# A change to a kernel

A Trainium2 kernel in Tile for eight cores. Each change is traced through the code before it is run; then its result is given, and at the end why.

## The inputs

From the reference program:

~~~python
D_MODEL = 1024
BATCH = 1
SEQ = 1024
DEPTH = 1
CHUNK = 64
CONV_WIDTH = 512
CONV_GROUPS = 8
CONV_TAPS = 3
N_HEADS = 8
HEAD_DIM = 64
ATTN_WIDTH = N_HEADS * HEAD_DIM
D_FF = 4 * D_MODEL
Q_BLOCK = 128
N_MOD = 6
EPS = 1e-6
IN_COLS = 3 * CONV_WIDTH + 3 * ATTN_WIDTH + 2 * D_MODEL
kernel_name = "hybrid_shortconv_stickbreaking_block"
_drawn_inputs = setup_float32
def setup_float32(seed: int = 0) -> dict:
    key = jax.random.key(0)
    ks = jax.random.split(key, 16)
    f32 = jnp.float32
    L, D = DEPTH, D_MODEL
    def nrm(k, shape, fan_in):
        return jax.random.normal(k, shape, f32) * (fan_in ** -0.5)
    def gain(k):
        return 1.0 + 0.05 * jax.random.normal(k, (L, D), f32)
    return {
        "x": jax.random.normal(ks[0], (BATCH, SEQ, D), f32),
        "c": jax.random.normal(ks[1], (BATCH, D), f32),
        "w_ada": nrm(ks[2], (L, D, N_MOD * D), D) * 0.5,
        "b_ada": 0.01 * jax.random.normal(ks[3], (L, N_MOD * D), f32),
        "g_pre_mix": gain(ks[4]),
        "g_post_mix": gain(ks[5]),
        "g_pre_mlp": gain(ks[6]),
        "g_post_mlp": gain(ks[7]),
        "w_in": nrm(ks[8], (L, D, IN_COLS), D),
        "conv_w": nrm(ks[9], (L, CONV_TAPS, CONV_WIDTH), CONV_TAPS),
        "w_proj_conv": nrm(ks[10], (L, CONV_WIDTH, D), CONV_WIDTH),
        "w_proj_attn": nrm(ks[11], (L, ATTN_WIDTH, D), ATTN_WIDTH),
        "w_out": nrm(ks[12], (L, D, D), D),
        "w_mlp_in": nrm(ks[13], (L, D, D_FF), D),
        "w_mlp_out": nrm(ks[14], (L, D_FF, D), D_FF),
    }
def setup_float32(seed=0):
    import zlib
    import numpy as np
    out = dict(_drawn_inputs(seed))
    spreads = {}
    factors = {'b_ada': 3.55, 'g_post_mlp': 2.777}
    for name, (base, spread) in spreads.items():
        noise = np.random.default_rng([zlib.crc32(name.encode()), seed]).standard_normal(out[name].shape)
        drawn = base * np.exp(spread * noise) if base else spread * noise
        out[name] = __import__('jax').numpy.asarray(drawn.astype(out[name].dtype))
    for name, factor in factors.items():
        out[name] = (out[name] * factor).astype(out[name].dtype)
    return out
def setup_inputs():
    return {k: jnp.asarray(v).astype(jnp.bfloat16) for k, v in setup_float32(0).items()}
~~~

## The kernel

This version passes the check below. Parts that the changes do not touch are left out, as marked.

~~~python
from contextlib import ExitStack
import numpy as np
from concourse import mybir, bass
import concourse.tile as tile
from concourse.libnrt import PhysicalAddress, get_dma_mask_from_physical, logical_to_physical_core_id
ACT = mybir.ActivationFunctionType
ALU = mybir.AluOpType
AX = mybir.AxisListType
BF = mybir.dt.bfloat16
F32 = mybir.dt.float32
ET = mybir.EngineType
G8 = [list(range(8))]
SH = ("core_a", "core_b", "hbm")
EPS = 1e-6
NEG = 30000.0
# ... lines 16 to 18 left out
        "w_ada": (None, SH, None),
        "c": (None, SH),
        "conv_w": (None, None, SH),
    }
def _consts():
    j = np.arange(128)[:, None]
    m = np.arange(128)[None, :]
    ident = (j == m).astype(np.float32)
    ntri = -(j >= m).astype(np.float32)
    nones = -np.ones((128, 128), np.float32)
    mask = np.where(j >= m, -NEG, 0.0).astype(np.float32)
    return np.concatenate([ident, ntri, nones, mask], axis=1).astype(mybir.dt.np(BF))
def _parity():
    r = np.arange(8)[:, None] % 2
    return np.repeat(r, 128, axis=1).astype(np.float32).astype(mybir.dt.np(BF))
def kernel(tc, ins, outs):
    nc = tc.nc
    x_in = ins["x"][0]
    out = outs[0][0]
    pid = nc.partition_id()
    es = ExitStack()
    with es:
        sb = es.enter_context(tc.sbuf_pool(name="sb", bufs=1))
        ps = es.enter_context(tc.psum_pool(name="ps", bufs=1))
        es1 = ExitStack()
        s1 = es1.enter_context(tc.sbuf_pool(name="s1", bufs=1))
        es.enter_context(tc.manual_schedule(engines={ET.PE, ET.Activation, ET.DVE, ET.Pool, ET.SP}))
        def mm_tile(name):
            return ps.tile([128, 512], F32, name=name, tag="mm", bufs=2)
        def zz_tile(name):
            return ps.tile([128, 512], F32, name=name, tag="zz", bufs=4)
        def tp_tile(name):
            return ps.tile([128, 8, 128], BF, name=name, tag="tp", bufs=1)
        def acc_tile(name):
            return ps.tile([128, 512], F32, name=name, tag="acc", bufs=1)
        def small(name, n=1, dt=F32):
            return sb.tile([128, n], dt, name=name)
        xr = sb.tile([128, 1024], BF, name="xr")
        nc.sync.dma_start(out=xr[:], in_=x_in)
        cT = small("cT", 1, BF)
        nc.scalar.dma_start(out=cT[:], in_=ins["c"][:, :].rearrange("b p -> p b"))
        wada = s1.tile([128, 6144], BF, name="wada")
        wa_in = ins["w_ada"][0]
        nc.scalar.dma_start(out=wada[:, 0:2048], in_=wa_in[:, 0:2048])
        cst = sb.tile([128, 512], BF, name="cst")
        ctab = nc.inline_tensor(_consts(), name="consts_tab")
        ptab = nc.inline_tensor(_parity(), name="parity_tab")
        nc.sync.dma_start(out=cst[:], in_=ctab[:])
        ident = cst[:, 0:128]
        ntri = cst[:, 128:256]
        nones = cst[:, 256:384]
        maskb = cst[:, 384:512]
        prm = s1.tile([128, 128], BF, name="prm")
        nc.vector.memset(prm[:], 0.0)
        prm2 = s1.tile([128, 128], BF, name="prm2")
        nc.vector.memset(prm2[:], 0.0)
        w_in = ins["w_in"][0]
        wraw = s1.tile([128, 8, 640], BF, name="wraw")
        gates = []
        def wcol(s):
            d = nc.sync.dma_start(out=wraw[:, :, 64 * s:64 * s + 64], in_=w_in[:, bass.ds(pid * 64 + 512 * s, 64)].rearrange("(k p) n -> p k n", p=128))
            while gates:
                after(d, gates.pop(), "gate")
        wcol(3)
        nc.sync.dma_start(out=prm[0:48, :], in_=ins["b_ada"][0].rearrange("(j p) -> j p", p=128))
        nc.sync.dma_start(out=prm[48:56, :], in_=ins["g_pre_mix"][0].rearrange("(j p) -> j p", p=128))
        wcol(4)
        wcol(2)
        wcol(5)
        chain = []
        def hold():
            gates.append(nc.gpsimd.nop())
        def after(d, inst, why):
            tc.add_manual_dep(d.ins, inst.ins.name, mybir.DependencyInfo(mybir.DependencyClass.Sync, mybir.DependencyReason.DATA), reason=why)
        def bulk(dst, src):
            d = nc.sync.dma_start(out=dst, in_=src)
            while gates:
                after(d, gates.pop(), "gate")
            if len(chain) >= 2:
                after(d, chain[-2], "throttle")
# ... lines 99 to 108 stand in the diff
        hTb = s1.tile([128, 8, 4, 128], BF, name="hTb")
        tG = sb.tile([128, 8, 2, 128], BF, name="tG")
# ... lines 111 to 126 stand in the diff
        xp = tp_tile("xp")
        xT = s1.tile([128, 8, 128], BF, name="xT")
        for k in range(8):
            nc.tensor.transpose(xp[:, k, :], xh[:, k * 128:(k + 1) * 128], ident)
        nc.vector.tensor_copy(xT[:, 0:4, :], xp[:, 0:4, :])
        nc.scalar.copy(xT[:, 4:8, :], xp[:, 4:8, :])
        msA = small("msA", 16)
        nc.vector.tensor_copy(msA[:], mpA[:, 0:16])
        prmT_ps = mm_tile("prmT_ps")
        nc.tensor.matmul(prmT_ps[:, 0:128], lhsT=prm[:], rhs=ident, start=True, stop=True)
        prmT = small("prmT", 128)
        nc.vector.tensor_copy(prmT[:], prmT_ps[:, 0:128])
        cs = ExitStack()
        cc = cs.enter_context(tc.collective(replica_groups=G8, shared_outs=[mgA[:], hTa[:], hTb[:], mgB[:], tG[:], Ec[:], Ea[:]], sems=7))
        sA, sXa, sXb, sB, sC, sAt, sG = cc.sems
        iA = cc.remote_dma_broadcast_einops(mgA[:], msA[:], remote_sem=sA, repeat="R p f -> S p R f")
        iXa = cc.remote_dma_broadcast_einops(hTa[:].rearrange("p r k t -> p r (k t)"), xT[:, 0:4, :].rearrange("p k t -> p (k t)"), remote_sem=sXa, repeat="R p f -> S p R f")
        iXb = cc.remote_dma_broadcast_einops(hTb[:].rearrange("p r k t -> p r (k t)"), xT[:, 4:8, :].rearrange("p k t -> p (k t)"), remote_sem=sXb, repeat="R p f -> S p R f")
        hold()
        cc.wait_inc(sA, iA, acquire=[mgA[:]])
        keep_warm(12)
        def mod_sum(mg, lo, n, nm):
            md = small("md" + nm, n)
            nc.vector.tensor_reduce(md[:], mg[:].rearrange("p r j -> p j r"), axis=AX.X, op=ALU.add)
            nc.vector.tensor_tensor(md[:], md[:], prmT[:, lo:lo + n], ALU.add)
            return md
        md1 = mod_sum(mgA, 0, 16, "a")
        gs1 = small("gs1", 8)
        nc.vector.scalar_tensor_tensor(gs1[:], md1[:, 8:16], 1.0, prmT[:, 48:56], ALU.add, ALU.mult)
        sh1 = small("sh1", 8, BF)
        nc.vector.tensor_copy(sh1[:], md1[:, 0:8])
# ... lines 158 to 166 stand in the diff
            wscale(k, 128, 384, act=(k % 4 == 2))
        dsp = small("dsp")
        nc.scalar.activation(dsp[:], mhalf[:], ACT.Softplus)
        wcol(0)
        wcol(1)
        nc.sync.dma_start(out=wraw[:, :, 384:640], in_=w_in[:, bass.ds(pid * 256 + 3072, 256)].rearrange("(k p) n -> p k n", p=128))
        nc.sync.dma_start(out=prm2[0:8, :], in_=ins["g_pre_mlp"][0].rearrange("(j p) -> j p", p=128))
        nc.sync.dma_start(out=prm2[8:16, :], in_=ins["g_post_mix"][0].rearrange("(j p) -> j p", p=128))
        nc.sync.dma_start(out=prm2[16:24, :], in_=ins["g_post_mlp"][0].rearrange("(j p) -> j p", p=128))
        for i in range(2):
            nc.sync.dma_start(out=prm2[32:35, 64 * i:64 * i + 64], in_=ins["conv_w"][0])
        nc.sync.dma_start(out=prm2[36:37, :], in_=ptab[bass.ds(pid, 1), :])
        bulk(wada[:, 2048:4096], wa_in[:, 2048:4096])
        bulk(wada[:, 4096:6144], wa_in[:, 4096:6144])
        wpc = sb.tile([128, 4, 1024], BF, name="wpc")
        wpa = sb.tile([128, 4, 1024], BF, name="wpa")
        wo = sb.tile([128, 8, 1024], BF, name="wo")
        for dst, nm in ((wpc, "w_proj_conv"), (wpa, "w_proj_attn")):
            for h in range(2):
                bulk(dst[:, 2 * h:2 * h + 2, :], ins[nm][0][256 * h:256 * (h + 1), :].rearrange("(s p) n -> p s n", p=128))
        for h in range(4):
            bulk(wo[:, 2 * h:2 * h + 2, :], ins["w_out"][0][256 * h:256 * (h + 1), :].rearrange("(k p) n -> p k n", p=128))
        w1 = ins["w_mlp_in"][0]
        w2 = ins["w_mlp_out"][0]
        NG = 8
        wis, wos = [], []
        def load_group(g, pool, bufs):
            a = pool.tile([128, 8, 512], BF, name="wi", tag="w8", bufs=bufs)
            b = pool.tile([128, 4, 1024], BF, name="wmo", tag="w8", bufs=bufs)
            for h in range(2):
                bulk(a[:, 4 * h:4 * h + 4, :], w1[512 * h:512 * (h + 1), g * 512:(g + 1) * 512].rearrange("(k p) n -> p k n", p=128))
            for h in range(2):
                bulk(b[:, 2 * h:2 * h + 2, :], w2[g * 512 + 256 * h:g * 512 + 256 * (h + 1), :].rearrange("(k p) n -> p k n", p=128))
            wis.append(a)
# ... lines 201 to 215 stand in the diff
        def proj(p, g, c, ks):
            for k in ks:
                nc.tensor.matmul(p[:], lhsT=wt[:, k, g * 128:(g + 1) * 128], rhs=hx(k, c), start=(k == 0), stop=(k == 7))
        qT = s1.tile([64, 1024], BF, name="qT")
        kT = s1.tile([64, 1024], BF, name="kT")
        vT = s1.tile([128, 1024], BF, name="vT")
        vN = s1.tile([128, 8, 128], BF, name="vN")
        bS = s1.tile([128, 512], BF, name="bS")
        uS = s1.tile([128, 1024], BF, name="uS")
        vc = s1.tile([128, 514], BF, name="vc")
        nc.vector.memset(vc[0:64, 0:2], 0.0)
        H = [slice(0, 512), slice(512, 1024)]
# ... lines 228 to 238 stand in the diff
            nc.vector.tensor_scalar(vT[64:128, H[c]], p2[c][64:128, :], bias[64:128, 2:3], None, ALU.add)
        for c in range(2):
            proj(p1[c], 1, c, range(4, 8))
            nc.scalar.activation(qT[:, H[c]], p1[c][64:128, :], ACT.Identity, bias=bq[64:128, :], scale=0.125)
            proj(p2[c], 2, c, range(4, 8))
            nc.vector.tensor_scalar(kT[:, H[c]], p2[c][0:64, :], bias[0:64, 2:3], None, ALU.add)
# ... lines 245 to 275 stand in the diff
                nc.tensor.matmul(mpB[:, j:j + 1], lhsT=wada[:, (16 + j) * 128:(17 + j) * 128], rhs=cT[:], start=True, stop=True)
            nc.vector.tensor_copy(msB[:], mpB[:, 0:32])
            incs["B"] = cc.remote_dma_broadcast_einops(mgB[:], msB[:], remote_sem=sB, repeat="R p f -> S p R f")
            cc.wait_inc(sB, incs["B"], acquire=[mgB[:]])
        p0 = [None, None]
# ... lines 281 to 295 stand in the diff
            yb = s1.tile([128, 512], BF, name="yb")
            nc.vector.tensor_scalar(ya[:], vc[:, 2:514], prmT2[:, 34:35], None, ALU.mult)
            nc.vector.scalar_tensor_tensor(yb[:], vc[:, 1:513], prmT2[:, 33:34], ya[:], ALU.mult, ALU.add)
            nc.vector.scalar_tensor_tensor(ya[:], vc[:, 0:512], prmT2[:, 32:33], yb[:], ALU.mult, ALU.add)
            nc.vector.tensor_tensor(yb[:], ya[:], bS[:], ALU.mult)
            for c in range(2):
                P = slice(64 * c, 64 * c + 64)
                nc.vector.tensor_scalar(oC[0:64, H[c]], yb[P, :], m_even[P, :], None, ALU.mult)
# ... lines 304 to 313 stand in the diff
                if n == 0:
                    pgs[c, i] = mm_tile("pg")
                proj(pgs[c, i], 3 + i, c, range(2 * n, 2 * n + 2))
                if n == 3:
                    tanhs.append((c, i))
                    if phase["exp"]:
                        flush_tanh()
            return run
        def flush_tanh():
            while tanhs:
                c, i = tanhs.pop(0)
                nc.scalar.activation(tg[:, 4 * c:4 * c + 4, i, :], pgs[c, i][:].rearrange("p (s t) -> p s t", s=4), ACT.Tanh, bias=bg[:, i:i + 1], scale=0.5)
# ... lines 326 to 342 stand in the diff
            for h in range(2):
                p = mm_tile("pv")
# ... lines 345 to 352 stand in the diff
                if fillers:
# ... lines 354 to 361 stand in the diff
            p = zz_tile("pz")
            lo = qlo(i, c)
            diag = i >= 4 * c
            nc.tensor.matmul(p[:, lo:512], lhsT=kT[:, i * 128:(i + 1) * 128], rhs=qT[:, c * 512 + lo:(c + 1) * 512], start=True, stop=not diag)
            if diag:
                nc.tensor.matmul(p[:, lo:lo + 128], lhsT=ident, rhs=maskb, start=False, stop=True)
            s = s1.tile([128, 512], BF, name="sp", tag="sp", bufs=8)
            nc.scalar.activation(s[:, lo:512], p[:, lo:512], ACT.Softplus)
            zs[i, c], sp[i, c] = p, s
            last = 4 * c + 3
            if i == last - 1:
                Ss[i, c] = sp[last, c]
            elif i < last - 1:
                S = s1.tile([128, 512], BF, name="S", tag="S", bufs=6)
                l1, l2 = qlo(i + 1, c), qlo(i + 2, c)
                if l2 > l1:
                    nc.vector.tensor_copy(S[:, l1:l2], sp[i + 1, c][:, l1:l2])
                nc.vector.tensor_tensor(S[:, l2:512], Ss[i + 1, c][:, l2:512], sp[i + 1, c][:, l2:512], ALU.add)
                Ss[i, c] = S
        def tri(i, c):
            p = zs[i, c]
            lo = qlo(i, c)
            last = 4 * c + 3
            nc.tensor.matmul(p[:, lo:512], lhsT=ntri, rhs=sp[i, c][:, lo:512], start=False, stop=(i == last), skip_group_check=True)
            if i < last:
                l1 = qlo(i + 1, c)
                nc.tensor.matmul(p[:, l1:512], lhsT=nones, rhs=Ss[i, c][:, l1:512], start=False, stop=True, skip_group_check=True)
            a = s1.tile([128, 512], BF, name="aT", tag="aT", bufs=4)
            nc.scalar.activation(a[:, lo:512], p[:, lo:512], ACT.Exp)
            ats[i, c] = a
        def av(i, c):
            lo = qlo(i, c)
            if i == 4 * c + 3:
                po[c] = acc_tile("po")
                nc.tensor.matmul(po[c][:], lhsT=zcol[:], rhs=cst[:], start=True, stop=False)
            nc.tensor.matmul(po[c][:, lo:512], lhsT=vN[:, i, :], rhs=ats[i, c][:, lo:512], start=False, stop=(i == 0))
            if i == 0:
                nc.vector.tensor_copy(oS[:, H[c]], po[c][:])
# ... lines 400 to 436 stand in the diff
        flush_tanh()
        cc.wait_inc(sC, incs["C"], acquire=[Ec[:]])
        cc.wait_inc(sAt, iAt, acquire=[Ea[:]])
        iG = cc.remote_dma_broadcast_einops(tG[:].rearrange("p r i t -> p r (i t)"), tg[:].rearrange("p s i t -> p s (i t)"), remote_sem=sG, rearrange="R p S f -> S p R f")
        cc.wait_inc(sG, iG, acquire=[tG[:]])
# ... lines 442 to 452 stand in the diff
        for g in range(2, 7):
            load_group(g, s2, 10)
        def ymm(E, w, h):
            p = zz_tile("py")
            for m in range(4):
                for s in range(4):
                    nc.tensor.matmul(p[:, m * 128:(m + 1) * 128], lhsT=w[:, s, (4 * h + m) * 128:(4 * h + m + 1) * 128], rhs=E[:, s, :], start=(s == 0), stop=(s == 3))
            return p
        m1 = s2.tile([128, 2, 512], BF, name="m1")
        m2 = s2.tile([128, 2, 512], BF, name="m2")
        mT = s2.tile([128, 8, 128], BF, name="mT")
        pyc = [ymm(Ec2, wpc, h) for h in range(2)]
        pya = [ymm(Ea2, wpa, h) for h in range(2)]
        def r3(ap):
            return ap.rearrange("p (k t) -> p k t", k=4)
        def gate(h, i):
            return tG[:, 4 * i + 2 * h:4 * i + 2 * h + 2, :, :].rearrange("p r j t -> p (r j) t")
        for h in range(2):
            nc.vector.scalar_tensor_tensor(r3(m1[:, h, :]), gate(h, 0), 1.0, r3(pyc[h][:]), ALU.add, ALU.mult)
        for h in range(2):
            nc.vector.scalar_tensor_tensor(r3(m2[:, h, :]), gate(h, 1), 1.0, r3(pya[h][:]), ALU.add, ALU.mult)
# ... lines 474 to 491 stand in the diff
        def sqc(h):
            nc.scalar.activation(jk[:], um[:, H[h]], ACT.Square, scale=1.0 / 32.0, accum_out=sqC[:, h:h + 1])
        def umf(h):
            nc.vector.tensor_tensor(um[:, H[h]], pm[h][:], r1[:, H[h]], ALU.mult)
        def sqb(h):
            nc.vector.scalar_tensor_tensor(jk2[:], um[:, H[h]], 2.0 / 1024.0, xr[:, H[h]], ALU.mult, ALU.mult, accum_out=sqB[:, h:h + 1])
# ... lines 498 to 506 stand in the diff
        nc.gpsimd.tensor_tensor(rm[:], sA_[:], mhalf[:], ALU.pow)
        nc.vector.tensor_tensor(tB[:], sqB[:, 0:1], sqB[:, 1:2], ALU.add)
# ... lines 509 to 521 stand in the diff
            for k in range(4 * h, 4 * h + 4):
                nc.tensor.transpose(hp[h][:, k, :], xh2[:, k * 128:(k + 1) * 128], ident)
            for k in range(4 * h, 4 * h + 4):
                if h == 1:
# ... lines 526 to 583 stand in the diff
~~~

## The check

Each version is built for the chip and then run in the instruction-level simulator with its race detector on. The run must end, and the outputs must be finite and agree with the reference within bounds. A version can fail by a data race, a semaphore race, a deadlock, NaN or inf, wrong values, a read of memory that it has not written, or a refusal by the build. The simulator fills memory that was never written with NaN and refuses most reads of bytes that still belong to an earlier tile. Tile gives a tile its slot at its first write; tiles of one tag take their slots in the order in which the code first writes them, while other ready work may be reordered; a deadlock over slots is found when the kernel is built.

## Change 1, to the kernel above

~~~diff
--- before.py
+++ after.py
@@ -99,10 +99,10 @@
             chain.append(d)
         mhalf = small("mhalf")
         nc.gpsimd.memset(mhalf[:], -0.5)
-        def rsqrt(r, m):
-            e = sb.tile([128, 1], F32, name="rse", tag="rse", bufs=4)
-            nc.gpsimd.tensor_scalar(e[:], m[:], EPS, None, ALU.add)
-            nc.gpsimd.tensor_tensor(r[:], e[:], mhalf[:], ALU.pow)
+        zcol = small("zcol", 128, BF)
+        nc.vector.memset(zcol[:], 0.0)
+        ones = small("ones", 128, BF)
+        nc.gpsimd.memset(ones[:], 1.0)
         mgA = sb.tile([128, 8, 16], F32, name="mgA")
         mgB = sb.tile([128, 8, 32], F32, name="mgB")
         hTa = s1.tile([128, 8, 4, 128], BF, name="hTa")
@@ -111,16 +111,23 @@
         Ec = sb.tile([128, 8, 128], BF, name="Ec")
         Ea = sb.tile([128, 8, 128], BF, name="Ea")
         junk = s1.tile([128, 1024], BF, name="junk")
-        ssx = small("ssx")
-        nc.scalar.activation(junk[:], xr[:], ACT.Square, scale=1.0 / 32.0, accum_out=ssx[:])
+        ssh = small("ssh", 2)
+        ssxe = small("ssxe")
         rsx = small("rsx")
-        rsqrt(rsx, ssx)
+        nc.scalar.activation(junk[:, 0:512], xr[:, 0:512], ACT.Square, scale=1.0 / 32.0, accum_out=ssh[:, 0:1])
+        nc.vector.scalar_tensor_tensor(junk[:, 512:1024], xr[:, 512:1024], 1.0 / 1024.0, xr[:, 512:1024], ALU.mult, ALU.mult, accum_out=ssh[:, 1:2])
+        nc.gpsimd.tensor_scalar(ssxe[:], ssh[:, 0:1], ssh[:, 1:2], EPS, ALU.add, ALU.add)
+        nc.gpsimd.tensor_tensor(rsx[:], ssxe[:], mhalf[:], ALU.pow)
         xh = s1.tile([128, 1024], BF, name="xh")
         nc.vector.tensor_scalar(xh[:], xr[:], rsx[:], None, ALU.mult)
         def keep_warm(n, w=512):
             warm = acc_tile("warm")
             for _ in range(n):
-                nc.tensor.matmul(warm[:, 0:w], lhsT=ident, rhs=cst[:, 0:w], start=True, stop=True)
+                if w <= 128:
+                    nc.tensor.matmul(warm[:, 0:w], lhsT=zcol[:], rhs=zcol[:, 0:w], start=True, stop=True)
+                else:
+                    nc.tensor.matmul(warm[:, 0:w], lhsT=ident, rhs=cst[:, 0:w], start=True, stop=True)
+        keep_warm(32, 128)
         mpA = mm_tile("mpA")
         for j in range(16):
             nc.tensor.matmul(mpA[:, j:j + 1], lhsT=wada[:, j * 128:(j + 1) * 128], rhs=cT[:], start=True, stop=True)
@@ -158,9 +165,11 @@
         cc.wait_inc(sXa, iXa, acquire=[hTa[:]])
         cc.wait_inc(sXb, iXb, acquire=[hTb[:]])
         wt = s1.tile([128, 8, 640], BF, name="wt")
-        def wscale(k, lo, hi, act=False):
+        def wscale(k, lo, hi, act=False, pool=False):
             if act:
                 nc.scalar.activation(wt[:, k, lo:hi], wraw[:, k, lo:hi], ACT.Copy, scale=gs1[:, k:k + 1])
+            elif pool:
+                nc.gpsimd.tensor_scalar(wt[:, k, lo:hi], wraw[:, k, lo:hi], gs1[:, k:k + 1], None, ALU.mult)
             else:
                 nc.vector.tensor_scalar(wt[:, k, lo:hi], wraw[:, k, lo:hi], gs1[:, k:k + 1], None, ALU.mult)
         for k in range(8):
@@ -201,15 +210,17 @@
             wos.append(b)
         load_group(0, sb, 4)
         load_group(1, sb, 4)
-        pb = mm_tile("pb")
         bias = small("bias", 5)
         bq = small("bq")
         bg = small("bg", 2)
         def biasmm(gs):
+            pb = acc_tile("pb")
             for g in gs:
                 for k in range(8):
                     nc.tensor.matmul(pb[:, g:g + 1], lhsT=wraw[:, k, g * 128:(g + 1) * 128], rhs=sh1[:, k:k + 1], start=(k == 0), stop=(k == 7))
-            nc.vector.tensor_copy(bias[:, gs[0]:gs[-1] + 1], pb[:, gs[0]:gs[-1] + 1])
+            for lo, hi in ((0, 1), (1, 3), (3, 5)):
+                if lo in gs:
+                    nc.vector.tensor_copy(bias[:, lo:hi], pb[:, lo:hi])
         def hx(k, c):
             t = hTa if k < 4 else hTb
             return t[:, 4 * c:4 * c + 4, k % 4, :]
@@ -228,11 +239,16 @@
         p1 = [None, None]
         p2 = [None, None]
         for c in range(2):
-            p1[c], p2[c] = zz_tile("p1"), zz_tile("p2")
+            mk = zz_tile if c == 0 else mm_tile
+            p1[c], p2[c] = mk("p1"), mk("p2")
             proj(p1[c], 1, c, range(0, 4))
             proj(p2[c], 2, c, range(0, 4))
         biasmm([1, 2])
         nc.vector.tensor_scalar(bq[:], bias[:, 1:2], 0.125, None, ALU.mult)
+        for k in range(8):
+            wscale(k, 0, 128, pool=True)
+        for k in range(8):
+            wscale(k, 384, 640, pool=True)
         def u_evac(c):
             nc.vector.tensor_scalar(uS[64:128, H[c]], p1[c][0:64, :], bias[0:64, 1:2], None, ALU.add)
         def v_evac(c):
@@ -245,31 +261,24 @@
             if c == 0:
                 u_evac(0)
                 v_evac(0)
-        u_evac(1)
-        v_evac(1)
         prmT2_ps = tp_tile("prmT2_ps")
         nc.tensor.transpose(prmT2_ps[:, 0, :], prm2[:], ident)
         prmT2 = small("prmT2", 128)
-        nc.vector.tensor_copy(prmT2[:], prmT2_ps[:, 0, :])
         m_odd = prmT2[:, 36:37]
         m_even = small("m_even")
-        nc.vector.tensor_scalar(m_even[:], m_odd, -1.0, 1.0, ALU.mult, ALU.add)
-        for k in range(8):
-            wscale(k, 0, 128)
-        ones = small("ones", 128, BF)
-        nc.vector.memset(ones[:], 1.0)
         oC = s1.tile([128, 1024], BF, name="oC")
         tg = s1.tile([128, 8, 2, 128], BF, name="tg")
         msB = small("msB", 32)
         incs = {}
         tanhs = []
         phase = {"exp": False}
-        def f_vp():
+        def vN_make(c):
             vp = tp_tile("vp")
-            for t in range(8):
+            for t in range(4 * c, 4 * c + 4):
                 nc.tensor.transpose(vp[:, t, 0:64], vT[64:128, t * 128:(t + 1) * 128], ident[64:128, 64:128])
-            nc.vector.tensor_scalar(vN[:, :, 0:64], vp[:, :, 0:64], m_even[:], None, ALU.mult)
-            nc.vector.tensor_scalar(vN[:, :, 64:128], vp[:, :, 0:64], m_odd, None, ALU.mult)
+            ts = slice(4 * c, 4 * c + 4)
+            nc.vector.tensor_scalar(vN[:, ts, 0:64], vp[:, ts, 0:64], m_even[:], None, ALU.mult)
+            nc.vector.tensor_scalar(vN[:, ts, 64:128], vp[:, ts, 0:64], m_odd, None, ALU.mult)
         def f_modb():
             mpB = mm_tile("mpB")
             for j in range(32):
@@ -281,15 +290,13 @@
         def f_p0(c, n):
             def run():
                 if n == 0:
-                    p0[c] = mm_tile("p0")
+                    p0[c] = acc_tile("p0") if c == 0 else mm_tile("p0")
                 proj(p0[c], 0, c, range(2 * n, 2 * n + 2))
-                if n == 3:
-                    P = slice(64 * c, 64 * c + 64)
-                    nc.vector.scalar_tensor_tensor(vc[P, 2:514], p0[c][64:128, :], bias[64:128, 0:1], uS[64:128, H[c]], ALU.add, ALU.mult)
-                    nc.vector.tensor_scalar(bS[P, :], p0[c][0:64, :], bias[0:64, 0:1], None, ALU.add)
-                    if c == 1:
-                        conv_taps()
             return run
+        def p0_evac(c):
+            P = slice(64 * c, 64 * c + 64)
+            nc.vector.scalar_tensor_tensor(vc[P, 2:514], p0[c][64:128, :], bias[64:128, 0:1], uS[64:128, H[c]], ALU.add, ALU.mult)
+            nc.vector.tensor_scalar(bS[P, :], p0[c][0:64, :], bias[0:64, 0:1], None, ALU.add)
         def conv_taps():
             nc.vector.tensor_copy(vc[64:128, 0:2], vc[0:64, 512:514])
             ya = s1.tile([128, 512], BF, name="ya")
@@ -304,10 +311,8 @@
                 nc.vector.tensor_scalar(oC[64:128, H[c]], yb[P, :], m_odd[P, :], None, ALU.mult)
             incs["C"] = cc.remote_dma_broadcast_einops(Ec[:], oC[:].rearrange("p (s f) -> p s f", s=8), remote_sem=sC, rearrange="R p S f -> S p R f")
         def f_wg():
-            biasmm([3, 4])
+            biasmm([0, 3, 4])
             nc.vector.tensor_scalar(bg[:], bias[:, 3:5], 0.5, None, ALU.mult)
-            for k in range(8):
-                wscale(k, 384, 640)
         pgs = {}
         def f_pg(c, i, n):
             def run():
@@ -326,17 +331,18 @@
         Ds = []
         mods = []
         gs2 = small("gs2", 8)
-        vcol2 = small("vcol2", 8)
+        vcols = []
         def modvecs():
             md2 = mod_sum(mgB, 16, 32, "b")
             nc.vector.scalar_tensor_tensor(gs2[:], md2[:, 16:24], 1.0, prmT2[:, 0:8], ALU.add, ALU.mult)
             for lo, gcol, sc in ((0, 8, 0.5), (24, 16, 1.0)):
                 v = small("v%d" % gcol, 8)
                 nc.vector.scalar_tensor_tensor(v[:], md2[:, lo:lo + 8], sc, prmT2[:, gcol:gcol + 8], ALU.mult, ALU.mult)
-                D = s1.tile([128, 8, 128], BF, name="D", tag="D", bufs=2)
-                for j in range(8):
-                    nc.vector.tensor_scalar(D[:, j, :], ident, v[:, j:j + 1], None, ALU.mult)
-                Ds.append(D)
+                vcols.append(v)
+            D = s1.tile([128, 8, 128], BF, name="D")
+            for j in range(8):
+                nc.vector.tensor_scalar(D[:, j, :], ident, vcols[0][:, j:j + 1], None, ALU.mult)
+            Ds.append(D)
             mods.append(md2)
         def bvec(D, nm):
             r = sb.tile([128, 1024], F32, name="r" + nm)
@@ -345,8 +351,7 @@
                 nc.tensor.matmul(p[:], lhsT=ones[:], rhs=D[:, 4 * h:4 * h + 4, :].rearrange("p a b -> p (a b)"), start=True, stop=True)
                 nc.vector.tensor_copy(r[:, H[h]], p[:])
             return r
-        fillers = [f_vp, lambda: biasmm([0])] + [f_p0(c, n) for c in range(2) for n in range(4)]
-        fillers += [f_modb, f_wg]
+        fillers = [f_p0(c, n) for c in range(2) for n in range(4)]
         fillers += [f_pg(c, i, n) for c in range(2) for i in range(2) for n in range(4)]
         def fill(n):
             for _ in range(n):
@@ -354,8 +359,6 @@
                     fillers.pop(0)()
         sp, Ss, zs, ats, po = {}, {}, {}, {}, {}
         oS = s1.tile([128, 1024], BF, name="oS")
-        zcol = small("zcol", 128, BF)
-        nc.vector.memset(zcol[:], 0.0)
         def qlo(i, c):
             return max(0, 128 * (i - 4 * c))
         def zt(i, c):
@@ -400,37 +403,49 @@
         P1 = [(i, 0) for i in (3, 2, 1, 0)]
         P2 = [(i, 1) for i in (7, 6, 5, 4)]
         P3 = [(i, 1) for i in (3, 2, 1, 0)]
-        for t in P1:
+        def exp_on(on):
+            phase["exp"] = on
+            if on:
+                flush_tanh()
+        for t in P1[:2]:
             zt(*t)
-        fill(4)
+        f_wg()
+        for t in P1[2:]:
+            zt(*t)
+        nc.vector.tensor_copy(prmT2[:], prmT2_ps[:, 0, :])
+        nc.vector.tensor_scalar(m_even[:], m_odd, -1.0, 1.0, ALU.mult, ALU.add)
+        v_evac(1)
+        u_evac(1)
+        fill(3)
         for t in P1:
             tri(*t)
-        phase["exp"] = True
-        fill(6)
-        phase["exp"] = False
-        for t, u in zip(P1, P2):
+        vN_make(0)
+        fill(2)
+        p0_evac(0)
+        for n, (t, u) in enumerate(zip(P1, P2)):
             av(*t)
             zt(*u)
-        fill(5)
+        vN_make(1)
+        fill(4)
+        p0_evac(1)
         for t in P2:
             tri(*t)
-        phase["exp"] = True
-        flush_tanh()
-        fill(6)
-        phase["exp"] = False
-        for t, u in zip(P2, P3):
+        exp_on(True)
+        f_modb()
+        fill(4)
+        exp_on(False)
+        for n, (t, u) in enumerate(zip(P2, P3)):
             av(*t)
             zt(*u)
+            if n == 1:
+                conv_taps()
+        fill(3)
+        for t in P3:
+            tri(*t)
+            exp_on(True)
             fill(1)
         modvecs()
-        fill(1)
         for t in P3:
-            tri(*t)
-            phase["exp"] = True
-            flush_tanh()
-            fill(1)
-        for t in P3:
-            fill(1)
             av(*t)
         iAt = cc.remote_dma_broadcast_einops(Ea[:], oS[:].rearrange("p (s f) -> p s f", s=8), remote_sem=sAt, rearrange="R p S f -> S p R f")
         fill(100)
@@ -442,11 +457,12 @@
         cs.close()
         Ec2 = sb.tile([128, 4, 128], BF, name="Ec2")
         Ea2 = sb.tile([128, 4, 128], BF, name="Ea2")
-        for e2, e in ((Ec2, Ec), (Ea2, Ea)):
+        def pair_sum(e2, e):
             ev = e[:].rearrange("p (s two) f -> p s two f", two=2)
             nc.vector.tensor_tensor(e2[:], ev[:, :, 0, :], ev[:, :, 1, :], ALU.add)
+        pair_sum(Ec2, Ec)
         r1 = bvec(Ds[0], "1")
-        r2 = bvec(Ds[1], "2")
+        pair_sum(Ea2, Ea)
         sh2 = mods[0][:, 8:16]
         es1.close()
         s2 = es.enter_context(tc.sbuf_pool(name="s2", bufs=1, reuse_waits="tile"))
@@ -474,18 +490,15 @@
             nc.vector.tensor_tensor(mT[:, 4 * h:4 * h + 4, :], r3(m1[:, h, :]), r3(m2[:, h, :]), ALU.add)
         jk = s2.tile([128, 512], BF, name="jk")
         pm = [mm_tile("pm") for _ in range(2)]
-        for kh in range(2):
-            for h in range(2):
-                for k in range(4 * kh, 4 * kh + 4):
-                    nc.tensor.matmul(pm[h][:], lhsT=mT[:, k, :], rhs=wo[:, k, H[h]], start=(k == 0), stop=(k == 7))
+        for h in range(2):
+            for k in range(8):
+                nc.tensor.matmul(pm[h][:], lhsT=mT[:, k, :], rhs=wo[:, k, H[h]], start=(k == 0), stop=(k == 7))
         um = s2.tile([128, 1024], F32, name="um", tag="um")
         x1 = s2.tile([128, 1024], F32, name="x1")
         jk2 = s2.tile([128, 512], BF, name="jk2")
         sqA = small("sqA", 2)
         sqB = small("sqB", 2)
         sqC = small("sqC", 2)
-        ssxe = small("ssxe")
-        nc.vector.tensor_scalar(ssxe[:], ssx[:], EPS, None, ALU.add)
         sA_, rm, rx, tC, tB = (small(n) for n in ("sA_", "rm", "rx", "tC", "tB"))
         def sqa(h):
             nc.scalar.activation(jk[:], pm[h][:], ACT.Square, scale=0.5 / 32.0, accum_out=sqA[:, h:h + 1])
@@ -498,9 +511,9 @@
         sqa(0)
         umf(0)
         sqb(0)
+        sqc(0)
         sqa(1)
         umf(1)
-        sqc(0)
         sqc(1)
         sqb(1)
         nc.gpsimd.tensor_scalar(sA_[:], sqA[:, 0:1], sqA[:, 1:2], EPS, ALU.add, ALU.add)
@@ -509,13 +522,15 @@
         nc.vector.tensor_scalar(tC[:], sqC[:, 0:1], sqC[:, 1:2], rm[:], ALU.add, ALU.mult)
         nc.vector.tensor_scalar(tC[:], tC[:], tB[:], rm[:], ALU.add, ALU.mult)
         nc.vector.tensor_scalar(tC[:], tC[:], ssxe[:], EPS, ALU.add, ALU.max)
+        umr = s2.tile([128, 512], F32, name="umr")
+        nc.scalar.activation(umr[:], um[:, H[0]], ACT.Copy, scale=rm[:])
+        nc.gpsimd.tensor_tensor(x1[:, H[0]], umr[:], xr[:, H[0]], ALU.add)
         nc.gpsimd.tensor_tensor(rx[:], tC[:], mhalf[:], ALU.pow)
+        nc.vector.scalar_tensor_tensor(x1[:, H[1]], um[:, H[1]], rm[:], xr[:, H[1]], ALU.mult, ALU.add)
         keep_warm(13)
         xh2 = s2.tile([128, 1024], BF, name="xh2")
         hp = [tp_tile("hp"), ps.tile([128, 8, 128], BF, name="hp2", tag="zz", bufs=4)]
         h2T = s2.tile([128, 8, 128], BF, name="h2T")
-        for h in range(2):
-            nc.vector.scalar_tensor_tensor(x1[:, H[h]], um[:, H[h]], rm[:], xr[:, H[h]], ALU.mult, ALU.add)
         nc.scalar.activation(xh2[:, H[0]], x1[:, H[0]], ACT.Copy, scale=rx[:])
         nc.vector.tensor_scalar(xh2[:, H[1]], x1[:, H[1]], rx[:], None, ALU.mult)
         for h in range(2):
@@ -526,58 +541,83 @@
                     nc.vector.tensor_scalar(h2T[:, k, :], hp[h][:, k, :], gs2[:, k:k + 1], sh2[:, k:k + 1], ALU.mult, ALU.add)
                 else:
                     nc.scalar.activation(h2T[:, k, :], hp[h][:, k, :], ACT.Identity, bias=sh2[:, k:k + 1], scale=gs2[:, k:k + 1])
-        pf = [mm_tile("pf") for _ in range(2)]
-        ffs = []
-        def mlp_in(g):
+        pT = [[mm_tile("pT0") for _ in range(2)], [zz_tile("pT1") for _ in range(2)]]
+        for w in range(2):
+            for h in range(2):
+                nc.tensor.matmul(pT[w][h][:, 0:256], lhsT=zcol[:], rhs=cst[:, 0:256], start=True, stop=True)
+        ffs = {}
+        def mlp_in(g, w):
             p = zz_tile("pff")
             for j in range(4):
                 for k in range(8):
-                    nc.tensor.matmul(p[:, j * 128:(j + 1) * 128], lhsT=wis[g][:, k, j * 128:(j + 1) * 128], rhs=h2T[:, k, :], start=(k == 0), stop=(k == 7))
-            rl = s2.tile([128, 512], BF, name="rl", tag="rl", bufs=2)
-            nc.scalar.activation(rl[:], p[:], ACT.Relu)
-            f = s2.tile([128, 512], BF, name="ff", tag="ff", bufs=2)
+                    nc.tensor.matmul(p[:, j * 64:(j + 1) * 64], lhsT=wis[g][:, k, j * 128:(j + 1) * 128], rhs=h2T[:, k, 64 * w:64 * w + 64], start=(k == 0), stop=(k == 7))
+            rl = s2.tile([128, 256], BF, name="rl", tag="rl", bufs=2)
+            nc.scalar.activation(rl[:], p[:, 0:256], ACT.Relu)
+            f = s2.tile([128, 256], BF, name="ff", tag="ff", bufs=3)
             nc.vector.tensor_tensor(f[:], rl[:], rl[:], ALU.mult)
-            ffs.append(f)
-        def mlp_out(g):
-            for j in range(4):
-                for h in range(2):
-                    nc.tensor.matmul(pf[h][:], lhsT=ffs[g][:, j * 128:(j + 1) * 128], rhs=wos[g][:, j, H[h]], start=(g == 0 and j == 0), stop=(g == NG - 1 and j == 3))
-        mlp_in(0)
-        for g in range(1, NG):
-            if g == 2:
+            ffs[g, w] = f
+        def mlp_out(g, w):
+            f = ffs[g, w]
+            for m in range(8):
+                for j in range(4):
+                    nc.tensor.matmul(pT[w][m // 4][:, (m % 4) * 64:(m % 4 + 1) * 64], lhsT=wos[g][:, j, m * 128:(m + 1) * 128], rhs=f[:, j * 64:(j + 1) * 64], start=False, stop=(g == NG - 1 and j == 3), skip_group_check=True)
+        res = s2.tile([128, 1024], BF, name="res")
+        outr = out.rearrange("(r p) f -> p r f", p=128)
+        sqT = {}
+        oU = {}
+        def tail_evac(w):
+            sqT[w] = s2.tile([128, 2, 256], BF, name="sqT", tag="sqT", bufs=2)
+            oU[w] = s2.tile([128, 2, 4, 64], BF, name="oU", tag="oU", bufs=2)
+            for h in range(2):
+                nc.scalar.activation(sqT[w][:, h, :], pT[w][h][:, 0:256], ACT.Square, scale=1.0 / 32.0)
+            for h in (1, 0):
+                nc.vector.tensor_tensor(oU[w][:, h], pT[w][h][:, 0:256].rearrange("p (m t) -> p m t", m=4), vcols[1][:, 4 * h:4 * h + 4].unsqueeze(2).to_broadcast([128, 4, 64]), ALU.mult)
+        def tail_send(w):
+            P = slice(64 * w, 64 * w + 64)
+            st = acc_tile("st")
+            tpt = tp_tile("tpt")
+            for h in (1, 0):
+                for m in range(4):
+                    nc.tensor.transpose(tpt[P, 4 * h + m, :], oU[w][:, h, m, :], ident)
+            for m in range(8):
+                nc.tensor.matmul(st[P, 0:1], lhsT=sqT[w][:, m // 4, (m % 4) * 64:(m % 4 + 1) * 64], rhs=ones[:, 0:1], start=(m == 0), stop=(m == 7))
+            rf = small("rf%d" % w)
+            sf = small("sf%d" % w)
+            nc.vector.tensor_scalar(sf[P, :], st[P, 0:1], EPS, None, ALU.add)
+            nc.gpsimd.tensor_tensor(rf[P, :], sf[P, :], mhalf[P, :], ALU.pow)
+            for h in range(2):
+                nc.vector.scalar_tensor_tensor(res[P, H[h]], tpt[P, 4 * h:4 * h + 4, :].rearrange("p m t -> p (m t)"), rf[P, :], x1[P, H[h]], ALU.mult, ALU.add)
+            nc.sync.dma_start(out=outr[P, 0, :], in_=res[P, :])
+            for arm in tc.SwitchCoreId([ET.Pool, ET.SP], n=256):
+                me = arm.logical % 8
+                base = arm.logical - me
+                root = logical_to_physical_core_id(base, arm.pa.node_id, trn_type="TRN2")
+                tgt = PhysicalAddress.from_phys(root)
+                mask = get_dma_mask_from_physical(arm.pa.phys, tgt.phys)
+                if me == 0:
+                    cf.wait_entry_barrier(synchronizes=[fin[0][:], fin[1][:]])
+                    inc = sum(bin(get_dma_mask_from_physical(logical_to_physical_core_id(base + r, arm.pa.node_id, trn_type="TRN2"), tgt.phys)).count("1") for r in range(1, 8))
+                    for h in range(2):
+                        cf.wait_inc(cf.sems[2 * w + h], inc, acquire=[fin[h][P]])
+                        nc.sync.dma_start(out=outr[P, 1:8, H[h]], in_=fin[h][P, 1:8, :])
+                else:
+                    for h in range(2):
+                        cf.remote_dma(fin[h][P, me, :], res[P, H[h]], remote_sem=cf.sems[2 * w + h], pid=tgt.pnc, routing_id=tgt.rid, dma_engine_mask=mask)
+        A, B = 0, 1
+        units = [(0, A), (1, A), (2, A), (0, B), (3, A), (1, B), (4, A), (2, B), (5, A), (3, B), (6, A), (4, B), (7, A), (5, B), (6, B), (7, B)]
+        mlp_in(*units[0])
+        for n in range(1, 16):
+            mlp_in(*units[n])
+            if n == 14:
+                tail_send(A)
+            mlp_out(*units[n - 1])
+            if units[n - 1] == (0, B):
                 load_group(7, sb, 4)
-            mlp_in(g)
-            mlp_out(g - 1)
-        mlp_out(NG - 1)
-        uf = s2.tile([128, 1024], F32, name="uf", tag="um")
-        res = s2.tile([128, 1024], BF, name="res")
-        for h in range(2):
-            nc.vector.tensor_tensor(uf[:, H[h]], pf[h][:], r2[:, H[h]], ALU.mult)
-        sqf = small("sqf", 2)
-        for h in range(2):
-            nc.scalar.activation(jk[:], pf[h][:], ACT.Square, scale=1.0 / 32.0, accum_out=sqf[:, h:h + 1])
-        fin = [sb.tile([128, 8, 512], BF, name="fin", tag="w8", bufs=4) for _ in range(2)]
-        cf = es.enter_context(tc.collective(replica_groups=G8, shared_outs=[fin[0][:], fin[1][:]], sems=2))
-        rf = small("rf")
-        sf = small("sf")
-        nc.gpsimd.tensor_scalar(sf[:], sqf[:, 0:1], sqf[:, 1:2], EPS, ALU.add, ALU.add)
-        nc.gpsimd.tensor_tensor(rf[:], sf[:], mhalf[:], ALU.pow)
-        outr = out.rearrange("(r p) f -> p r f", p=128)
-        for h in range(2):
-            nc.vector.scalar_tensor_tensor(res[:, H[h]], uf[:, H[h]], rf[:], x1[:, H[h]], ALU.mult, ALU.add)
-            nc.sync.dma_start(out=outr[:, 0, H[h]], in_=res[:, H[h]])
-        for arm in tc.SwitchCoreId([ET.Pool, ET.SP], n=256):
-            me = arm.logical % 8
-            base = arm.logical - me
-            root = logical_to_physical_core_id(base, arm.pa.node_id, trn_type="TRN2")
-            tgt = PhysicalAddress.from_phys(root)
-            mask = get_dma_mask_from_physical(arm.pa.phys, tgt.phys)
-            if me == 0:
-                cf.wait_entry_barrier(synchronizes=[fin[0][:], fin[1][:]])
-                inc = sum(bin(get_dma_mask_from_physical(logical_to_physical_core_id(base + r, arm.pa.node_id, trn_type="TRN2"), tgt.phys)).count("1") for r in range(1, 8))
-                for h in range(2):
-                    cf.wait_inc(cf.sems[h], inc, acquire=[fin[h][:]])
-                    nc.sync.dma_start(out=outr[:, 1:8, H[h]], in_=fin[h][:, 1:8, :])
-            else:
-                for h in range(2):
-                    cf.remote_dma(fin[h][:, me, :], res[:, H[h]], remote_sem=cf.sems[h], pid=tgt.pnc, routing_id=tgt.rid, dma_engine_mask=mask)
+            if units[n - 1] == (1, B):
+                fin = [sb.tile([128, 8, 512], BF, name="fin", tag="w8", bufs=4) for _ in range(2)]
+                cf = es.enter_context(tc.collective(replica_groups=G8, shared_outs=[fin[0][:], fin[1][:]], sems=4))
+            if units[n - 1] == (7, A):
+                tail_evac(A)
+        mlp_out(*units[15])
+        tail_evac(B)
+        tail_send(B)
~~~

### Trace

1. Hunks, in order.
- `rsqrt` goes; `zcol`, `ones` are made early.
- x statistics are split into `ssh`, `ssxe`; a zero `keep_warm(32, 128)` is added on tag acc.
- `wscale` gains a Pool form.
- `pb` moves from mm to acc; `p1[1]`, `p2[1]` move to mm; `p0[0]` to acc.
- `u_evac(1)`, `v_evac(1)`, the `prmT2` copy and `m_even` move later; `f_vp` splits into `vN_make(c)`.
- `p0_evac` and `conv_taps` are called directly; `f_modb`, `f_wg` leave the fillers.
- One `D`, no `r2`; `vcols` holds the vectors.
- `x1` is partly on ACT and Pool (`umr`); `ssxe` is reused.
- The MLP runs in 64-token halves into `pT` (2 mm, 2 zz); the tail has transposes, `st` on acc, `tpt` on tp.
- `cf` has 4 semaphores, opened mid-loop; `tail_send` runs twice.

2. x statistics. ACT writes `ssh[:, 0:1]`, DVE writes `ssh[:, 1:2]`. Factors are (1/32)² and 1/1024, so both are shares of the mean square. Pool adds them and EPS, all in SBUF. `ssxe` later feeds `tC`; its old second definition is removed. No printed line still names `rsqrt`, `ssx` or `vcol2`.

3. Warm-up reads `zcol[:, 0:128]`, filled by the vector memset written just above. `ones` is filled by Pool before any matmul reads it.

4. Could the acc tag (one slot) lock up? First writes in order: warm, warm(12), pb[1,2], pb[0,3,4], p0[0], po[0], po[1], later warm and st twice. `f_wg()` evacuates pb before `fill(3)` writes p0[0]. Fillers 0 to 2 are (0,0), (0,1), (0,2); `fill(2)` runs (0,3) and (1,0); then `p0_evac(0)` reads p0[0], before `av(3,0)` writes po[0]. po[0] is copied in `av(0,0)`, before `av(7,1)`. Between that and `av(0,1)` come `f_modb` and pg only, both on mm. Each release precedes the next writer on the queues.

5. mm (two slots). After mpA and prmT_ps come p1[1] and p2[1], read by the qT/kT evacuations and by `v_evac(1)`, `u_evac(1)`, which stand before filler (1,0) writes p0[1]. pg(0,0) starts in `fill(4)` with p0[1] live: two live. `p0_evac(1)` frees one before `f_modb` writes mpB. `fill(4)` then finishes pg(0,0), whose tanh flushes at once because `exp_on(True)` stands, and starts pg(0,1) once mpB is copied. `fill(3)` finishes pg(0,1); the first `exp_on(True)` in P3 flushes it before `fill(1)` starts pg(1,0). Consumed: 3+2+4+4+3+4 = 20 of 24; `fill(100)` takes the last four.

6. zz and the attention buffers. p1[0], p2[0] are evacuated in the c==0 trip, so four P1 tiles fit. All P1 `tri` precede P2 `zt`. aT has 4 and P1's four are consumed before P2's `tri`. sp has 8: P3 reuses P1's. S has 6: 2+2+4 makes eight, the seventh reusing one last read in P1's `tri`. No cycle results.

7. Moved reads. `vN_make(0)` needs `m_even`, `m_odd`: the prmT2 copy stands before it, and that copy also frees the single tp slot before vp is written. It makes t 0 to 3, used by P1; `vN_make(1)` makes 4 to 7 after `v_evac(1)`, used by P2. P3 needs 0 to 3 again. `p0_evac` needs bias column 0: `biasmm([0, 3, 4])` copies (0,1) and (3,5) and skips (1,3). `conv_taps` comes after both p0 evacuations and writes all of oC.

8. Pool scaling of wt columns 0:128 and 384:640 takes SBUF operands only. Its wraw loads are issued earlier on SP, and the printed gate nop precedes it on Pool, so no loop appears. B is now sent and waited before C; every core does so in the same order.

9. `x1`: ACT writes umr from `rm`, Pool adds xr, then the pow runs; `rm` is an earlier Pool result. Everything is SBUF and no loop forms. `sqc(0)` follows `umf(0)`. The pm loop still gives each bank one group of eight.

10. PSUM accumulation in `pT`. Each bank holds four column groups that interleave over g. Would a start clear neighbours? The zero matmul with `start=True` covers columns 0:256 on 128 partitions, then all use `start=False`. The Trainium skill states that a first matmul clears the bank's bits and sets those it writes, and later ones add where set. So all groups add onto zero.

11. zz in the MLP: pT1 holds two of four until the end, and hp2 is freed after h2T. Sixteen pff tiles then share two slots, each freed by its Relu. Rotation through all four would block on pT1, but slots are taken from a free pool, so that does not arise. mm: pm is read before pT0 takes both.

12. Units: (0,B) is index 3, so at n=4 `mlp_out(0,B)` ends group 0's use and `load_group(7)` takes two w8 slots; index 12 first needs it. (1,B) is index 5; at n=6 group 1 is done and fin takes the other two. (7,A) is index 12; `tail_evac(A)` at n=13 follows all eight A groups. ff has 3 and each lives one step.

13. Tail arithmetic. oU slices are [128, 64]; the transpose gives [64, 128] on partitions P, bf16 in and out, even runs. st sums eight 128-feature blocks, scaled by 1/1024. vcols[1] is indexed 4h+m, matching feature block m; its broadcast is [128, 4, 64]. x1[P] matches tokens 64w onward. The scaled sum is finite and agrees in meaning with the old r2 form. mhalf, sf, rf for Pool are in SBUF.

14. Collective tail. Semaphores 2w+h give 0, 1, 2, 3, each waited once with the same `inc`. Core 0 reads exactly fin[h][P, 1:8], which seven peers write. Peers do not depend on core 0's SP progress. `cf.wait_entry_barrier` is met twice on core 0: could the second hang? Its body is not printed, and no shown line consumes its state, so this remains the main uncertainty, not a shown fault.

15. Space: s1's D shrinks by 2 KiB; sb loses r2's 4 KiB; s2 gains umr 2, sqT 2, oU 2 KiB, less 1.5 for rl and ff. The growth is small.

16. Weighing: no certain fault was found. The riskiest new access is the interleaved accumulation in pT, closed by the zero matmul over `pT[w][h][:, 0:256]`; the repeated entry barrier keeps some doubt. The forecast is a pass.

Verdict before the run: it passes the check (chance of passing: 71 in 100).

### Result

The version passed the check.

## Why change 1 passed

A near version read memory that it had not written, or went out of bounds:

~~~text
concourse.bass_interp.WorkerFailure: Worker process crashed during simulation: 1 (exit code 1), 2 (exit code 1), 3 (exit code 1), 4 (exit code 1), 5 (exit code 1), 6 (exit code 1), 7 (exit code 1), 8 (exit code 1)
Worker 1 raised RuntimeError: Attempt to read data for psum tensor pb_404 (id: 14) accessed memory that's potentially conflicting with
- pb_328 (line 53, id: 10)
(The other workers' errors are in this exception's `raised`, and on stderr.)
~~~

From that version to this one:

~~~diff
--- before.py
+++ after.py
@@ -219,5 +219,7 @@
                 for k in range(8):
                     nc.tensor.matmul(pb[:, g:g + 1], lhsT=wraw[:, k, g * 128:(g + 1) * 128], rhs=sh1[:, k:k + 1], start=(k == 0), stop=(k == 7))
-            nc.vector.tensor_copy(bias[:, gs[0]:gs[-1] + 1], pb[:, gs[0]:gs[-1] + 1])
+            for lo, hi in ((0, 1), (1, 3), (3, 5)):
+                if lo in gs:
+                    nc.vector.tensor_copy(bias[:, lo:hi], pb[:, lo:hi])
         def hx(k, c):
             t = hTa if k < 4 else hTb
@@ -543,5 +545,5 @@
         for w in range(2):
             for h in range(2):
-                nc.tensor.matmul(pT[w][h][:, 0:256], lhsT=zcol[:], rhs=cst[:, 0:256], start=True, stop=False)
+                nc.tensor.matmul(pT[w][h][:, 0:256], lhsT=zcol[:], rhs=cst[:, 0:256], start=True, stop=True)
         ffs = {}
         def mlp_in(g, w):
~~~

The easiest place to break was `biasmm`. Change 1 moved `pb = acc_tile("pb")` inside it, so each call gets a fresh tile. It also turned the later call into `biasmm([0, 3, 4])`, whose matmuls write only columns 0, 3 and 4 of that tile.

The old copy covered `gs[0]:gs[-1] + 1`, here columns 0 to 4, and so would read columns 1 and 2, which this tile never wrote. The near version kept that copy. Its message says a read of `pb_404` met bytes that may still belong to `pb_328`. Those are the tiles of `biasmm([0, 3, 4])` and `biasmm([1, 2])` in the single acc slot: only these two calls make a tile named `pb`, and line 53, which the message prints, is the `return` of `acc_tile`. The rule, that most reads of bytes that still belong to an earlier tile are refused, comes from the check; the message shows one such refusal. The diff's other hunk, `stop=True` on the zero matmul into `pT`, touches no `pb`, and the message says nothing about it.

The line that holds it is `for lo, hi in ((0, 1), (1, 3), (3, 5)):` with `if lo in gs:`. For `[1, 2]` it copies 1:3; for `[0, 3, 4]` it copies 0:1 and 3:5. So only written columns are read, and `bias[:, 1:3]`, still needed by `v_evac(1)` and `u_evac(1)`, is left alone. In the kernel before the change one `pb` served every call, and the groups `[1, 2]`, `[0]` and `[3, 4]` had no gaps.

The trace in hindsight. The forecast was right. Step 7 comes nearest: it records that the copy "skips (1,3)". It treats this as a question of which bias columns exist, and never asks what the fresh `pb` holds there.

Step 4 is false in "come `f_modb` and pg only". Five fillers are used before the `fill(4)` that follows `av(0,0)`, so that call runs `f_p0(1, 1)`, `f_p0(1, 2)`, `f_p0(1, 3)` and the first pg filler. These are on mm too, so its acc conclusion stands.

Step 11 rested on slots coming from a free pool, and step 14 left the second `wait_entry_barrier` open. The pass settles both for the build and simulator only; the chip was not run. Step 16 ranked `pT` first and missed `pb`.

To carry over. When a tile shared by several calls becomes a fresh tile per call, or a call's column list gains a gap, check that each copy out of it reads only the columns that this call wrote.
